# A change to a kernel

A Trainium2 kernel in raw Bass. Each change is traced through the code before it is run; then its result is given, and at the end why.

## The inputs

From the reference program:

~~~python
D_MODEL = 1024
BATCH = 1
SEQ = 128
DEPTH = 1
DEC_BATCH = 1
DEC_SEQ = 512
PAST_LEN = 128
F32 = jnp.float32
GRID_W = 64
D_MIX = 512
A_HEADS = 8
A_HD = 64
A_LORA_W = 64
A_LORA_A = 64
A_LORA_G = 128
B_HEADS = 8
B_HD = 64
WIN_R = 8
WIN_C = 16
C_GROUP = 16
C_GROUPS = D_MIX // C_GROUP
C_STATE = 64
N_EXPERTS = 64
TOP_K = 8
N_GROUPS = 8
TOPK_GROUPS = 4
D_EXPERT = 128
D_SHARED = 128
ROUTED_SCALE = 2.5
LN_EPS = 1e-5
GN_EPS = 64e-5
NEG = -1e30
Q_BLOCK = 128
DN_ALPHA = (2 * DEPTH) ** 0.25
DN_BETA = (8 * DEPTH) ** -0.25
A_COLS = 3 * D_MIX + 2 * A_LORA_W + 2 * A_LORA_A + A_LORA_G
IN_COLS = A_COLS + 3 * D_MIX + D_MIX + 3 * D_MODEL
kernel_name = 'hybrid_rwkv7_natten_s5_moe_diffusion_step'
~~~

The reference program's inputs, by name, type and shape:

~~~text
x_prompt: float32 [1, 128, 1024]
x_sample: float32 [1, 512, 1024]
c: float32 [1, 1024]
cache_na_k: float32 [1, 1, 8, 128, 64]
cache_na_v: float32 [1, 1, 8, 128, 64]
state_rwkv: float32 [1, 1, 2, 8, 64, 64]
state_s5_re: float32 [1, 1, 2, 32, 64]
state_s5_im: float32 [1, 1, 2, 32, 64]
c_ctx: float32 [1024]
w_ada: float32 [1, 1024, 6144]
b_ada: float32 [1, 6144]
w_in: float32 [1, 1024, 7040]
rwkv_mu: float32 [1, 1920]
rwkv_w0: float32 [1, 2, 512]
rwkv_w2: float32 [1, 2, 64, 512]
rwkv_a0: float32 [1, 2, 512]
rwkv_a2: float32 [1, 2, 64, 512]
rwkv_g2: float32 [1, 128, 512]
rwkv_kk: float32 [1, 512]
rwkv_ka: float32 [1, 512]
rwkv_rk: float32 [1, 512]
rwkv_gn_g: float32 [1, 512]
rwkv_gn_b: float32 [1, 512]
na_rpb: float32 [1, 8, 15, 31]
s5_a_re: float32 [1, 2, 32, 64]
s5_a_im: float32 [1, 2, 32, 64]
s5_log_dt: float32 [1, 2, 32]
s5_b_re: float32 [1, 32, 64, 16]
s5_b_im: float32 [1, 32, 64, 16]
s5_c_re: float32 [1, 32, 16, 64]
s5_c_im: float32 [1, 32, 16, 64]
s5_d: float32 [1, 512]
s5_w_glu: float32 [1, 512, 512]
s5_b_glu: float32 [1, 512]
w_branch: float32 [1, 3, 512, 1024]
w_out: float32 [1, 1024, 1024]
ln1_g: float32 [1, 1024]
ln1_b: float32 [1, 1024]
router_w: float32 [1, 1024, 64]
router_bias: float32 [1, 64]
exp_w_gate: float32 [1, 64, 1024, 128]
exp_w_up: float32 [1, 64, 1024, 128]
exp_w_down: float32 [1, 64, 128, 1024]
sh_w_gate: float32 [1, 1024, 128]
sh_w_up: float32 [1, 1024, 128]
sh_w_down: float32 [1, 128, 1024]
ln2_g: float32 [1, 1024]
ln2_b: float32 [1, 1024]
~~~

## The kernel

This version passes the check below. Parts that the changes do not touch are left out, as marked.

~~~python
import itertools
from contextlib import ExitStack
import concourse.bass as bass
from concourse import mybir
from concourse.alu_op_type import AluOpType as ALU
F32 = mybir.dt.float32
F32R = mybir.dt.float32r
I32 = mybir.dt.int32
U32 = mybir.dt.uint32
ACT = mybir.ActivationFunctionType
AX = mybir.AxisListType
ds = bass.ds
P = 128
D = 1024
KT = D // P
TS, TP = 512, 128
N = TS + TP
NT = N // P
MIX = 512
MT = MIX // P
HEADS, HD = 8, 64
ACOLS = 3 * MIX + 2 * 64 + 2 * 64 + 128
RT = ACOLS // P
QCOL, KCOL, VCOL, UCOL, GCOL = ACOLS, ACOLS + MIX, ACOLS + 2 * MIX, ACOLS + 3 * MIX, ACOLS + 4 * MIX
# ... lines 25 to 30 left out
E_N, E_F, TOPK = 64, 128, 8
# ... lines 32 to 58 left out
def ts512(j):
    return ds(j * 512, 512)
# ... lines 61 to 63 left out
G_N, G_CH, G_ST = 32, 16, 64
# ... lines 65 to 69 left out
ROUND = 12582912.0
# ... lines 71 to 74 left out
ZCOLS = ([t * P for t in ZA] + [KCOL + q * P for q in range(MT)] + [QCOL + q * P for q in range(MT)]
# ... lines 76 to 92 left out
def s5_cmul(eng, link, out_re, out_im, xr, xi, yr, yi, t, negate_im=False):
# ... lines 94 to 106 left out
def front_phase(nc, m, a):
    with ExitStack() as ctx:
        def sb(name, shape, dt=F32):
            return ctx.enter_context(nc.sbuf_tensor(name, shape, dt))
        def pb(name, shape):
            return ctx.enter_context(nc.psum_tensor(name, shape, F32))
# ... lines 113 to 128 left out
        def s5b(name, shape):
            return s5c.enter_context(nc.sbuf_tensor(name, shape, F32))
# ... lines 131 to 211 left out
        with nc.Block() as block:
            @block.sync
            def _(sp):
                def tile_in(i):
                    if i < NZ:
                        col = ZCOLS[i]
                    else:
                        col = VCOL + (i % 4) * P
# ... lines 220 to 377 left out
            def _(pe):
                mm, turn = nc.tensor.matmul, nc.tensor.transpose
# ... lines 380 to 396 left out
                def ada_late(tau):
                    for j in LATE_TAU.get(tau, ()):
# ... lines 399 to 403 left out
                        for b in range(2):
                            for c in range(2):
                                col = 2 * (16 + j - 1 + b) + c
# ... lines 407 to 418 left out
                def local(i, d, j4):
# ... lines 420 to 422 left out
                    for j in range(4):
                        jj = 4 * j4 + j
                        for c in range(2):
                            for e in range(2):
                                pr = slice(e * G_ST, (e + 1) * G_ST)
# ... lines 428 to 440 left out
                def lora_mm(n):
                    kind, f, d = lora(n)
                    wt, tile = (w2, LW_T) if kind == 0 else (a2, LA_T)
                    pr = slice(d * HD, (d + 1) * HD)
# ... lines 445 to 549 left out
            def _(act):
# ... lines 551 to 601 left out
                def rooted(f):
                    act.wait_ge(m.r_n_mm, f + 1)
                    if f >= 2:
                        act.wait_ge(m.r_kkn, f - 1)
                    A(rn[:, f % 2, 0:TS], px[0][:], ACT.Sqrt)
                    A(rn[:, f % 2, TS:N], px[1][:, 0:TP], ACT.Sqrt).then_inc(m.r_rt, 1)
# ... lines 608 to 875 left out
def s5_scan(nc, m, a):
    NSL = 2 * NC
    with ExitStack() as ctx:
        def sb(name, shape):
            return ctx.enter_context(nc.sbuf_tensor(name, shape, F32))
# ... lines 881 to 890 left out
        def pb(name, shape):
            return ctx.enter_context(nc.psum_tensor(name, shape, F32))
# ... lines 893 to 907 left out
        with nc.Block() as block:
# ... lines 909 to 967 left out
            def _(act):
# ... lines 969 to 976 left out
                for n in range(16):
                    c, d, j4 = n // 8, n // 4 % 2, n % 4
                    act.wait_ge(m.s_zz_mm, n + 1)
                    nc.scalar.activation(zz[:, c, 4 * j4:4 * j4 + 4, d * NC:(d + 1) * NC], ps_z[:, n % 4, :, 0:NC],
                                         ACT.Identity).then_inc(m.s_zz_sb, 1)
# ... lines 982 to 1020 left out
        with nc.Block() as block:
# ... lines 1022 to 1034 left out
            def _(pe):
                nc.tensor.transpose(ps_g[0:G_ST, 0, 0:P], fin[:].rearrange("p c d j -> p (c d j)"), m.ident[:]).then_inc(m.s_fin_mm, 1)
                pe.wait_ge(m.s_lt, 80)
                def outputs(j4):
# ... lines 1039 to 1045 left out
                    for j in range(4):
                        for d in range(2):
                            for c in range(2):
                                for e in range(2):
                                    pr = slice(e * G_ST, (e + 1) * G_ST)
# ... lines 1051 to 1106 left out
            def _(act):
                def evict(j4):
                    act.wait_ge(m.s_y5_mm, 2 * j4 + 2)
                    nc.scalar.activation(by_token(j4, 1), y_out(j4, 1), ACT.Identity).then_inc(m.s_wt_sb, 1)
# ... lines 1111 to 1134 left out
def rwkv_phase(nc, m, a):
    with ExitStack() as ctx:
        def sb(name, shape):
            return ctx.enter_context(nc.sbuf_tensor(name, shape, F32))
# ... lines 1139 to 1201 left out
def attention_lane(nc, m, a, ctx):
# ... lines 1203 to 1205 left out
    def sb(name, shape):
        return ctx.enter_context(nc.sbuf_tensor(name, shape, F32))
# ... lines 1208 to 1286 left out
    def pe_lane(pe):
# ... lines 1288 to 1297 left out
        for h in range(HEADS):
# ... lines 1299 to 1301 left out
            for i in range(NT):
# ... lines 1303 to 1317 left out
                nc.tensor.transpose(ps_y[:, 0:P], p_sb[:, TS:TS + P], m.ident[:]).then_inc(m.n_tr, 1)
# ... lines 1319 to 1339 left out
        V = nc.vector
# ... lines 1341 to 1382 left out
    def act_lane(act):
        A = nc.scalar.activation
        for o in range(HSLOTS):
            yield
        def out(h, i):
# ... lines 1388 to 1390 left out
            A(y_tok[:, i, h * HD:(h + 1) * HD], ps_y[:, P:P + HD], ACT.Identity, scale=rinv[:]).then_inc(m.n_o, 1)
        for h in range(HEADS):
            for i in range(NT):
# ... lines 1394 to 1401 left out
                if i < QT:
# ... lines 1403 to 1405 left out
                    A(pT[:, 0:TS], ps_x[:], ACT.Identity).then_inc(m.n_pA, 1)
# ... lines 1407 to 1410 left out
def rwkv_units(nc, m, a):
# ... lines 1412 to 1414 left out
    with ExitStack() as ctx:
        def sb(name, shape):
            return ctx.enter_context(nc.sbuf_tensor(name, shape, F32))
# ... lines 1418 to 1434 left out
        bank = [banks[:, i] for i in range(4)]
# ... lines 1436 to 1457 left out
        with nc.Block() as block:
# ... lines 1459 to 1480 left out
            def _(pe):
                mm = nc.tensor.matmul
# ... lines 1483 to 1608 left out
            def _(dve):
                V = nc.vector
                fill = Lane(t_dve(dve), iter(()))
                def scans(n):
# ... lines 1613 to 1619 left out
                    V.tensor_tensor(dm[:], cs[:], cs[:, :, P // 2 - 1:P // 2].to_broadcast([P, MT, P]), ALU.subtract).then_inc(m.c_cs, 1)
                    dve.wait_ge(m.c_cs, n * 2 + 2)
                    V.tensor_tensor(dp[:], dm[:], sig[:], ALU.subtract).then_inc(m.c_d, 1)
                def sums(n):
                    dve.wait_ge(m.c_y, n * 2 + 2)
                    V.tensor_reduce(mv[:, 0], ys[:], AX.X, ALU.add).then_inc(m.c_sum, 1)
                    dve.wait_ge(m.c_sum, n + 1)
                    V.tensor_scalar(mv[:, 1], mv[:, 0], 1.0 / HD, None, ALU.mult).then_inc(m.c_mu, 1)
                def squares(n):
                    dve.wait_ge(m.c_sq, n + 1)
                    V.tensor_reduce(mv[:, 2], yq[:], AX.X, ALU.add).then_inc(m.c_sqs, 1)
# ... lines 1631 to 1707 left out
            def _(act):
# ... lines 1709 to 1730 left out
                for n in range(UNITS):
                    act.wait_ge(m.c_gr, n * 10 + 2)
                    for b in half:
                        A(lo[b], banks[b, 0:2, :, b], ACT.Identity).then_inc(m.c_L, 1)
                    rows, cols = coupling(n % 2)
                    A(lc[rows], banks[rows, 0:2, :, cols], ACT.Identity).then_inc(m.c_L, 1)
# ... lines 1737 to 1740 left out
                    for b, out in ((2, ktok), (3, btok)):
                        act.wait_ge(m.c_kb_mm, n * 2 + b - 1)
                        A(out[:], bank[b][:].rearrange("p q c -> p (q c)"), ACT.Identity).then_inc(m.c_kb, 1)
                    fill(FILL_TURNED[1])
                    for j in range(LJ):
                        for g in range(2):
# ... lines 1747 to 1749 left out
                            A(gg[b, g], bank[g][b, :, 0:HD], ACT.Identity).then_inc(m.c_gsb, 1)
                        if j == LJ - 1:
                            for e in range(2):
                                act.wait_ge(m.c_rh_mm, n * 2 + 2)
                                A(rhs[:, e], bank[2 + e][:, :, 0:HD], ACT.Identity).then_inc(m.c_rh, 1)
# ... lines 1755 to 1763 left out
                    A(un[:], u_ps, ACT.Identity, scale=-1.0).then_inc(m.c_un, 1)
# ... lines 1765 to 1767 left out
                    for e in range(2):
                        act.wait_ge(m.c_y_mm, n * 2 + e + 1)
                        A(ys[:, e:HEADS:2, :], bank[2 + e][:, :, 0:HD], ACT.Identity).then_inc(m.c_y, 1)
# ... lines 1771 to 1774 left out
            def _(pool):
# ... lines 1776 to 1790 left out
                def centre(n):
                    pool.wait_ge(m.c_mu, n + 1)
                    G.tensor_tensor(ys[:], ys[:], mv[:, 1].unsqueeze(2).to_broadcast([P, HEADS, HD]), ALU.subtract).then_inc(m.c_yc, 1)
                def scaled(n):
# ... lines 1795 to 1797 left out
                    G.tensor_tensor(ys[:], ys[:], mv[:, 3].unsqueeze(2).to_broadcast([P, HEADS, HD]), ALU.mult).then_inc(m.c_nrm, 1)
# ... lines 1799 to 1835 left out
def rwkv_finish(nc, m, a):
    with ExitStack() as ctx:
        def sb(name, shape):
            return ctx.enter_context(nc.sbuf_tensor(name, shape, F32))
# ... lines 1840 to 1846 left out
        ps_t = ctx.enter_context(nc.psum_tensor("ps_ft", [P, 2, 512], F32))
# ... lines 1848 to 1850 left out
        with nc.Block() as block:
            @block.sync
            def _(sp):
                sp.dma_start(g2[:], a["rwkv_g2"]).then_inc(m.f_w, 16)
                sp.dma_start(gg_[:], a["rwkv_gn_g"].partition_broadcast(P)).then_inc(m.f_gn, 16)
                sp.dma_start(gb[:], a["rwkv_gn_b"].partition_broadcast(P)).then_inc(m.f_gn, 16)
# ... lines 1857 to 1881 left out
            def _(pool):
                for t in range(NT):
                    if t >= 2:
                        pool.wait_ge(m.f_y, t - 1)
                    nc.gpsimd.tensor_tensor(bv[:, t % 2], m.vt[:, t].rearrange("p (h v) -> p h v", h=HEADS),
                                            m.bon[:, t].unsqueeze(2).to_broadcast([P, HEADS, HD]), ALU.mult).then_inc(m.f_bv, 1)
# ... lines 1888 to 1901 left out
            def _(act):
                for d in range(2):
                    act.wait_ge(m.f_s_mm, d + 1)
                    nc.scalar.activation(so[:, d].rearrange("v h k -> v (h k)"), ps_s[0:HD, d, :], ACT.Identity).then_inc(m.f_s, 1)
                for t in range(NT):
                    act.wait_ge(m.f_t_mm, t + 1)
                    nc.scalar.activation(ya[:, :, t * P:(t + 1) * P], ps_t[:, t % 2, :].rearrange("p (q c) -> p q c", q=MT),
                                         ACT.Identity).then_inc(m.f_t, 1)
# ... lines 1910 to 1913 left out
def merge_phase(nc, m, a):
    FT = D // P
    NH = N // 2
    ORDER = [(n, f) for n in (1, 2, 0) for f in range(FT)]
    LAST = len(ORDER)
    mT = m.mT
    with ExitStack() as c2:
        def sb2(name, shape, dt=F32):
# ... lines 1922 to 1928 stand in the diff
        gs = h2_flat[:, 4 * MIX:4 * MIX + 4 * N].rearrange("p (r n) -> p r n", r=4)
        pb_0, pb_1 = (c2.enter_context(nc.psum_tensor(x, [P, 2, 512], F32)) for x in ("ps_b0", "ps_b1"))
        (m.g_y0, m.g_y1, m.g_y2, m.g_w0, m.g_w1, m.g_w2, m.g_w3, m.g_s0, m.g_s1, m.g_s2, m.g_s3, m.g_yhi, m.g_ylo, m.g_whi,
         m.g_wlo, m.g_b_mm, m.g_pr, m.g_sum, m.o_w, m.o_x, m.o_g) = sems(
            nc, m, "g_y0 g_y1 g_y2 g_w0 g_w1 g_w2 g_w3 g_s0 g_s1 g_s2 g_s3 g_yhi g_ylo g_whi g_wlo g_b_mm g_pr g_sum "
            "o_w o_x o_g")
# ... lines 1935 to 1938 left out
        with nc.Block() as block:
            @block.sync
            def _(sp):
                for t, (n, f) in enumerate(ORDER):
# ... lines 1943 to 1953 left out
                    if t % 3 == 2:
                        sp.dma_start(m.wo[:, t // 3], w_out[:, t // 3]).then_inc(m.o_w, 16)
# ... lines 1956 to 1978 left out
            def _(act):
                A = nc.scalar.activation
                def rounded(t):
# ... lines 1982 to 1984 left out
                    A(w_hi[:, t % 2], w[:, t % 4], ACT.Identity).then_inc(m.g_whi, 1)
                def branch(b):
                    act.wait_ge(y_land[b], 16)
                    if b == 2:
                        act.wait_ge(m.g_b_mm, FT)
                    A(y_hi[:, b % 2], y_in[:, b % 2], ACT.Identity).then_inc(m.g_yhi, 1)
# ... lines 1991 to 1998 stand in the diff
                    if t + 1 < LAST:
                        rounded(t + 1)
                    if t % FT == FT - 3 and t // FT < 2:
                        branch(t // FT + 1)
                act.dma_start(m.x1[:, 0:NT - 1], a["x_sample"].rearrange("(t p) d -> p t d", p=P)).then_inc(m.o_x, 16)
                act.dma_start(m.x1[:, NT - 1], a["x_prompt"]).then_inc(m.o_x, 16)
            @block.vector
            def _(dve):
# ... lines 2007 to 2011 left out
                for t, (n, f) in enumerate(ORDER):
# ... lines 2013 to 2020 left out
                    if t >= FT:
                        dve.wait_ge(m.g_pr, t + 1)
                        V.tensor_tensor(mT[:, f], mT[:, f], pr[:, b], ALU.add).then_inc(m.g_sum, 1)
# ... lines 2024 to 2033 left out
JOBS = (N * TOPK + E_N * (SLOTS - 1)) // SLOTS + 1
JG = 4
GROUPS = (JOBS + JG - 1) // JG
JCOLS = JG * GROUPS + JG
def residual_router_phase(nc, m, a):
    FT = D // P
    GE = E_N // EGROUPS
    mT = m.mT
    SELECT = ((0, 2), (2, 4), (4, 5))
# ... lines 2043 to 2050 stand in the diff
        m8 = sb("ro_m8", [P, NT, EGROUPS, 8])
        top, gates, slot = m.top, m.gates, m.slot
        grp, rank = sb("ro_grp", [P, NT, EGROUPS]), sb("ro_rank", [P, NT, EGROUPS])
        gt, eq = sb("ro_gt", [P, NT, EGROUPS, EGROUPS]), sb("ro_eq", [P, NT, EGROUPS, EGROUPS])
        low = sb("ro_low", [P, EGROUPS, EGROUPS])
        sm = sb("ro_sum", [P, NT])
        before, ones = sb("ro_before", [P, P]), sb("ro_ones", [P, P])
        col_i, tok_i = sb("ro_coli", [P, P], I32), sb("ro_toki", [P, NT * TOPK + 1], I32)
        col, tok = sb("ro_col", [P, P]), sb("ro_tok", [P, NT * TOPK + 1])
        cnt, nb, end, start = (sb(x, [P, E_N]) for x in ("ro_cnt", "ro_nb", "ro_end", "ro_start"))
        pl, job, place = (sb(x, [P, NT, TOPK]) for x in ("ro_pl", "ro_job", "ro_place"))
        hot_p = wo[:].rearrange("p k c -> p (k c)")[:, 0:NT * TOPK * P].rearrange("p (q c) -> p q c", q=NT * TOPK)
        hot_j = mT[:].rearrange("p k n -> p (k n)")[:, 0:NT * TOPK * JCOLS].rearrange("p (q c) -> p q c", q=NT * TOPK)
        je = sb("ro_je", [P, 2])
        wg, wu, wd = sb("sh_wg", [P, KT, E_F]), sb("sh_wu", [P, KT, E_F]), sb("sh_wd", [P, D])
        sg, hu, hh = sb("sh_sg", [P, N]), sb("sh_hu", [P, N]), sb("sh_hh", [P, N])
        ps_o = ctx.enter_context(nc.psum_tensor("ps_mo", [P, 2, D], F32))
# ... lines 2068 to 2085 stand in the diff
                sp.dma_start(wu[:], a["sh_w_up"].rearrange("(k p) f -> p k f", p=P)).then_inc(m.u_w, 16)
                sp.dma_start(wd[:], a["sh_w_down"]).then_inc(m.u_wd, 16)
                for t in range(NT):
                    sp.wait_ge(m.o_h2, t + 1)
                    sp.dma_start(m.h2_dram[t * P:(t + 1) * P, :], h2[:, t % 2]).then_inc(m.o_hw[t % 2], 16)
                sp.wait_ge(m.o_hw[0], 16 * ((NT + 1) // 2))
                sp.wait_ge(m.o_hw[1], 16 * (NT // 2))
            @block.gpsimd
            def _(pool):
# ... lines 2095 to 2099 left out
                G.iota(tok_i[:, 0:NT * TOPK].rearrange("p (t j) -> p t j", t=NT), pattern=[[TOPK * P, NT], [1, TOPK]], base=1,
                       channel_multiplier=TOPK)
                G.iota(tok_i[:, NT * TOPK:], pattern=[[0, 1]], base=0, channel_multiplier=1).then_inc(m.t_iota, 1)
                pool.wait_ge(m.t_iota, 1)
                G.affine_select(out=low[:], in_=low[:], compare_op=ALU.is_ge, fill=0.0, base=-1,
                                pattern=[[1, EGROUPS], [-1, EGROUPS]], channel_multiplier=0)
                G.affine_select(out=before[:], in_=before[:], compare_op=ALU.is_ge, fill=0.0, base=-1,
# ... lines 2107 to 2112 stand in the diff
                    G.tensor_tensor(x, x, lng[:], ALU.mult).then_inc(m.o_pl, 1)
                    pool.wait_ge(m.o_pl, t + 1)
                    G.tensor_tensor(x, x, lnb[:], ALU.add).then_inc(m.o_ln, 1)
                for c, sl in enumerate(halves):
# ... lines 2117 to 2122 stand in the diff
                def project(t):
                    if t >= 2:
                        pe.wait_ge(m.o_tp, t - 1)
                    for h in range(2):
                        for k in range(FT):
                            last = mm(ps_o[:, t % 2, ts512(h)], mT[:, k, t * P:(t + 1) * P], wo[:, k, ts512(h)],
                                      start=(k == 0), stop=(k == FT - 1))
                    last.then_inc(m.o_mm, 1)
                def turn(t):
                    pe.wait_ge(m.o_h2, t + 1)
                    for h in range(2):
                        if t:
                            pe.wait_ge(m.o_ht, 2 * t + h - 1)
                        for k in range(4):
                            last = nc.tensor.transpose(ps_t[:, h, k * P:(k + 1) * P],
                                                       h2[:, t % 2, (4 * h + k) * P:(4 * h + k + 1) * P], m.ident[:])
                        last.then_inc(m.o_t_mm, 1)
                def logits(t):
                    if t == 0:
                        pe.wait_ge(m.t_w, 16)
                    pe.wait_ge(m.o_ht, 2 * t + 2)
# ... lines 2144 to 2157 stand in the diff
                    if t:
                        turn(t - 1)
# ... lines 2160 to 2169 stand in the diff
                        mm(ps_c[:, t, :], ones[:], chosen[:, u, :], start=(u == 0), stop=False)
                    mm(ps_c[:, t, :], before[:], chosen[:, t, :], start=(t == 0), stop=True)
# ... lines 2172 to 2193 stand in the diff
                def rooted(t):
                    act.wait_ge(m.o_sqv, t + 1)
                    A(mv[:, t, 3:4], mv[:, t, 2:3], ACT.Sqrt).then_inc(m.o_sq, 1)
                def turned(t):
                    for h in range(2):
                        act.wait_ge(m.o_t_mm, 2 * t + h + 1)
                        A(m.h2T[:, 4 * h:4 * h + 4, t * P:(t + 1) * P], ps_t[:, h].rearrange("p (k c) -> p k c", k=4),
                          ACT.Identity).then_inc(m.o_ht, 1)
                def scored(t0, t1):
                    act.wait_ge(m.t_mm, t1)
                    A(sc[:, t0:t1], ps[:, t0:t1], ACT.Sigmoid).then_inc(m.t_sc, 1)
                for t in range(NT):
                    rooted(t)
                    if t:
                        turned(t - 1)
                    if t == 3:
                        scored(0, 2)
                scored(2, 4)
                turned(NT - 1)
                scored(4, 5)
                for c, sl in enumerate(halves):
# ... lines 2215 to 2229 stand in the diff
                    dve.wait_ge(m.o_mm, t + 1)
                    V.tensor_tensor(tp[:, t % 2], ps_o[:, t % 2], g1[:, c], ALU.mult).then_inc(m.o_tp, 1)
                    dve.wait_ge(m.o_tp, t + 1)
                    link(V.scalar_tensor_tensor(x, x, ALPHA, tp[:, t % 2], ALU.mult, ALU.add))
                    norm_stats(V, dve, link, m, x, st[:, t], mv[:, t], m.o_sqv, m.o_sq, t)
                    V.tensor_scalar(x, x, mv[:, t, 0:1], mv[:, t, 3:4], ALU.subtract, ALU.mult).then_inc(m.o_nrm, 1)
                def modulate(t):
                    c = t // (NT - 1)
                    dve.wait_ge(m.o_ln, t + 1)
                    if t >= 2:
                        dve.wait_ge(m.o_t_mm, 2 * t - 2)
                        dve.wait_ge(m.o_hw[t % 2], 16 * (t // 2))
                    link(V.tensor_tensor(h2[:, t % 2], m.x1[:, t], s2[:, c], ALU.mult))
                    V.tensor_tensor(h2[:, t % 2], h2[:, t % 2], b2[:, c], ALU.add).then_inc(m.o_h2, 1)
                def select(i):
                    t0, t1 = SELECT[i]
                    n, T = t1 - t0, slice(t0, t1)
                    dve.wait_ge(m.t_sc, i + 1)
                    if i == 0:
                        dve.wait_ge(m.t_b, 16)
                        dve.wait_ge(m.t_const, 1)
                    link(V.tensor_tensor(sel[:, T], sc[:, T], rb[:].unsqueeze(1).to_broadcast([P, n, E_N]), ALU.add))
                    for t in range(t0, t1):
                        for g in range(EGROUPS):
                            last = V.max(m8[:, t, g], sel[:, t, g * GE:(g + 1) * GE])
                    link(last)
                    link(V.tensor_tensor(grp[:, T], m8[:, T, :, 0], m8[:, T, :, 1], ALU.add))
                    for t in range(t0, t1):
                        gj = grp[:, t].unsqueeze(1).to_broadcast([P, EGROUPS, EGROUPS])
                        gi = grp[:, t].unsqueeze(2).to_broadcast([P, EGROUPS, EGROUPS])
                        V.tensor_tensor(gt[:, t], gj, gi, ALU.is_gt)
                        last = V.tensor_tensor(eq[:, t], gj, gi, ALU.is_equal)
                    link(last)
                    link(V.tensor_tensor(eq[:, T], eq[:, T], low[:].unsqueeze(1).to_broadcast([P, n, EGROUPS, EGROUPS]), ALU.mult))
                    link(V.tensor_tensor(gt[:, T], gt[:, T], eq[:, T], ALU.add))
                    link(V.tensor_reduce(rank[:, T], gt[:, T], AX.X, ALU.add))
                    link(V.tensor_scalar(rank[:, T], rank[:, T], TOPG - 0.5, None, ALU.is_lt))
                    rk = rank[:, T].unsqueeze(3).to_broadcast([P, n, EGROUPS, GE])
                    s4 = sel[:, T].rearrange("p t (g e) -> p t g e", g=EGROUPS)
                    link(V.tensor_tensor(s4, s4, rk, ALU.mult))
                    link(V.tensor_scalar(rank[:, T], rank[:, T], -1.0, -NEG, ALU.add, ALU.mult))
                    link(V.tensor_tensor(s4, s4, rk, ALU.add))
                    for t in range(t0, t1):
                        last = V.max(top[:, t], sel[:, t])
                    link(last)
                    for t in range(t0, t1):
# ... lines 2276 to 2290 stand in the diff
                link(V.tensor_reduce(sm[:], gates[:], AX.X, ALU.add))
                link(V.reciprocal(sm[:], sm[:]))
                link(V.tensor_scalar(sm[:], sm[:], ROUTED_SCALE, None, ALU.mult))
                V.tensor_tensor(gates[:], gates[:], sm[:].unsqueeze(2).to_broadcast([P, NT, E_N]), ALU.mult)
                dve.wait_ge(m.t_cnt, 1)
                link(V.tensor_scalar(cnt[:], ps_c[:, NT, :], SLOTS / 2 - 0.5, 1.0 / SLOTS, ALU.add, ALU.mult))
                link(V.tensor_scalar(nb[:], cnt[:], ROUND, None, ALU.add))
                link(V.tensor_scalar(nb[:], nb[:], -ROUND, None, ALU.add))
# ... lines 2299 to 2304 stand in the diff
                    last = V.max(top[:, t], slot[:, t])
                link(last)
                link(V.tensor_scalar(pl[:], top[:], -SLOTS / 2 - 0.5, 1.0 / SLOTS, ALU.add, ALU.mult))
                link(V.tensor_scalar(job[:], pl[:], ROUND, None, ALU.add))
                link(V.tensor_scalar(job[:], job[:], -ROUND, None, ALU.add))
                link(V.scalar_tensor_tensor(place[:], job[:], -float(SLOTS), top[:], ALU.mult, ALU.add))
                link(V.tensor_scalar(place[:], place[:], -1.0, None, ALU.add))
                dve.wait_ge(m.o_mm, NT)
                for t in range(NT):
# ... lines 2314 to 2336 stand in the diff
            return ctx.enter_context(nc.sbuf_tensor(name, shape, dt))
# ... lines 2338 to 2344 stand in the diff
        scr = sb("me_scr", [P, 3])
        pick = sb("me_pick", [P, NT, TOPK, E_N])
        ps_x = ctx.enter_context(nc.psum_tensor("ps_jx", [P, 2, D], F32))
        ps_g, ps_u = (ctx.enter_context(nc.psum_tensor(x, [P, 512], F32)) for x in ("ps_jg", "ps_ju"))
        ps_d = ctx.enter_context(nc.psum_tensor("ps_jd", [P, D], F32))
        w_land, d_land, x_land = (sems(nc, m, " ".join(f"{x}{s}" for s in range(JG))) for x in ("j_w", "j_d", "j_x"))
# ... lines 2351 to 2355 left out
        def run(eng, group, more=0):
            end = eng.value_load(m.last_group[0:1, 0:1], min_val=0, max_val=GROUPS - 1)
# ... lines 2358 to 2363 left out
        with nc.Block() as block:
            @block.sync
            def _(sp):
                def group(i):
                    for s in range(JG):
                        n = i * JG + s
                        e = sp.value_load(m.jobs[0:1, ds(n, 1)], min_val=0, max_val=E_N - 1)
                        wait(sp, m.j_up, n - (JG - 1))
                        sp.dma_start(wg[:, s], gate_w[ds(e, 1)].rearrange("e p k f -> p (e k) f")).then_inc(w_land[s], 16)
                        sp.dma_start(wu[:, s], up_w[ds(e, 1)].rearrange("e p k f -> p (e k) f")).then_inc(w_land[s], 16)
                        wait(sp, m.j_dn, n - (JG - 1))
                        sp.dma_start(wd[:, s], a["exp_w_down"][ds(e, 1)].rearrange("e f d -> f (e d)")).then_inc(d_land[s], 16)
                run(sp, group)
            @block.gpsimd
            def _(pool):
# ... lines 2379 to 2381 left out
                def gather(s, n):
                    wait(pool, m.j_turn, n - (JG - 1))
# ... lines 2384 to 2387 left out
                    G.indirect_dma_start(xg[:, s], None, m.h2_dram, bass.IndirectOffsetOnAxis(ids[:, s:s + 1], axis=0),
                                         bounds_check=N - 1, oob_is_err=False).then_inc(x_land[s], 16)
                def scatter(i, s):
                    n, b = i * JG + s, s % 2
# ... lines 2392 to 2396 left out
                    absorb(1)
                    G.indirect_dma_start(m.yj_dram, bass.IndirectOffsetOnAxis(outs[:, b:b + 1], axis=0), yb[:, b], None,
                                         bounds_check=N * TOPK - 1, oob_is_err=False).then_inc(y_out[b], 16)
                def group(i):
                    for s in range(JG):
# ... lines 2402 to 2408 stand in the diff
                for s in range(JG):
                    pool.wait_ge(x_land[s], end * 16 + 32)
                for b in range(2):
                    pool.wait_ge(y_out[b], end * 32 + 32)
            @block.tensor
            def _(pe):
                mm = nc.tensor.matmul
                def turn(i, s, n):
                    pe.wait_ge(x_land[s], i * 16 + 16)
                    wait(pe, m.j_xt, n - 1)
                    for k in range(KT):
                        last = nc.tensor.transpose(ps_x[:, s % 2, k * P:(k + 1) * P], xg[:, s, k:D:KT], m.ident[:])
# ... lines 2421 to 2429 left out
                def down(i, s, n):
                    pe.wait_ge(d_land[s], i * 16 + 16)
                    pe.wait_ge(m.j_hh, n + 1)
                    wait(pe, m.j_y, n)
                    for h in range(2):
                        last = mm(ps_d[:, ts512(h)], hh[:], wd[:, s, ts512(h)], start=True, stop=True)
                    last.then_inc(m.j_dn, 1)
# ... lines 2437 to 2446 left out
                end = run(pe, group)
                down(end, JG - 1, end * JG + (JG - 1))
            @block.scalar
            def _(act):
                def turned(s, n):
                    act.wait_ge(m.j_turn, n + 1)
                    wait(act, m.j_up, n - 1)
                    nc.scalar.activation(xT[:, s], ps_x[:, s].rearrange("p (k c) -> p k c", k=KT), ACT.Identity).then_inc(m.j_xt, 1)
# ... lines 2455 to 2464 left out
                for c in range(2):
                    act.dma_start(m.g2[:, c], m.mods_dram[c, GATE2 * D:(GATE2 + 1) * D].partition_broadcast(P)).then_inc(m.j_vec, 16)
                act.dma_start(m.ln2g[:], a["ln2_g"].partition_broadcast(P)).then_inc(m.j_vec, 16)
                act.dma_start(m.ln2b[:], a["ln2_b"].partition_broadcast(P)).then_inc(m.j_vec, 16)
# ... lines 2469 to 2471 left out
            def _(dve):
                V = nc.vector
                def mul(n):
                    dve.wait_ge(m.j_sg, n + 1)
                    wait(dve, m.j_dn, n)
                    V.tensor_tensor(hh[:], sg[:], ps_u[:, 0:P], ALU.mult).then_inc(m.j_hh, 1)
# ... lines 2478 to 2498 left out
                end = run(dve, group)
                rows(end, JG - 1)
def combine_phase(nc, m, a):
    with ExitStack() as ctx:
        def sb(name, shape, dt=F32):
            return ctx.enter_context(nc.sbuf_tensor(name, shape, dt))
# ... lines 2505 to 2507 left out
        g2, lng, lnb = m.g2, m.ln2g, m.ln2b
# ... lines 2509 to 2516 left out
        with nc.Block() as block:
            @block.sync
            def _(sp):
                y_tok = m.yj_dram.rearrange("(t p j) d -> t p j d", p=P, j=TOPK)
                for q in range(2 * NT):
                    if q >= NR:
                        t, h = (q - NR) // 2, q % 2
                        sp.wait_ge(m.e_mm, 2 * t + h + 1)
                        if h:
                            sp.wait_ge(m.e_used, (t + 1) * (TOPK - BYPE))
                    sp.dma_start(rows[:, q % NR], y_tok[q // 2, :, (q % 2) * HALF:(q % 2 + 1) * HALF, :]).then_inc(m.e_land[q % NR], 16)
            @block.gpsimd
            def _(pool):
                def weights(t):
                    if t >= 2:
                        pool.wait_ge(m.e_mm, 2 * (t - 1))
                    nc.gpsimd.tensor_tensor(diag[:, t % 2], m.ident[:].unsqueeze(1).to_broadcast([P, BYPE, P]),
                                            m.gj[:, t, 0:BYPE].unsqueeze(2).to_broadcast([P, BYPE, P]), ALU.mult).then_inc(m.e_dg, 1)
                for t in range(2):
                    weights(t)
                for t in range(NT):
                    x = m.acc[:, t]
                    pool.wait_ge(m.e_nrm, t + 1)
                    nc.gpsimd.tensor_tensor(x, x, lng[:], ALU.mult).then_inc(m.e_pl, 1)
                    pool.wait_ge(m.e_pl, t + 1)
                    nc.gpsimd.tensor_tensor(x, x, lnb[:], ALU.add).then_inc(m.e_ln, 1)
                    pool.wait_ge(m.e_ln, t + 1)
                    o = a["y_prompt"] if t == NT - 1 else a["y_sample"][t * P:(t + 1) * P, :]
                    pool.dma_start(o, m.acc[:, t]).then_inc(m.e_out, 16)
# ... lines 2546 to 2569 left out
            def _(dve):
                V = nc.vector
                link = Chain(dve, m.e_dve)
                for t in range(NT):
# ... lines 2574 to 2580 left out
                    dve.wait_ge(m.e_used, (t + 1) * (TOPK - BYPE))
# ... lines 2582 to 2589 left out
def build(nc, a):
# ... lines 2591 to 2605 left out
    with ExitStack() as ctx:
        m.phase_sems = []
        def sb(stack, name, shape):
            return stack.enter_context(nc.sbuf_tensor(name, shape, F32))
        m.ident = sb(ctx, "ident", [P, P])
# ... lines 2611 to 2629 left out
        with ExitStack() as tail:
            m.x1 = sb(tail, "x1", [P, NT, D])
            m.mT = sb(tail, "mT", [P, D // P, N])
            m.h2T = sb(tail, "h2T", [P, KT, N])
            m.acc = sb(tail, "acc", [P, NT, D])
            m.gj = sb(tail, "gj", [P, NT, TOPK])
            m.slot, m.gates = sb(tail, "ro_slot", [P, NT, E_N]), sb(tail, "ro_gates", [P, NT, E_N])
# ... lines 2637 to 2646 stand in the diff
                residual_router_phase(nc, m, a)
            clear_sems(nc, m)
            m.g2 = sb(tail, "cb_g2", [P, 2, D])
            m.ln2g, m.ln2b = sb(tail, "cb_lng", [P, D]), sb(tail, "cb_lnb", [P, D])
            moe_phase(nc, m, a)
            clear_sems(nc, m)
            combine_phase(nc, m, a)
_INS = {
    "x_prompt": (TP, D), "x_sample": (TS, D), "c": (1, D), "cache_na_k": (HEADS, 128, HD),
    "cache_na_v": (HEADS, 128, HD), "state_rwkv": (2, HEADS, HD, HD), "state_s5_re": (2, 32, 64),
    "state_s5_im": (2, 32, 64), "c_ctx": (D,), "w_ada": (D, 6 * D), "b_ada": (6 * D,), "w_in": (D, GCOL + 3 * D),
# ... lines 2658 to 2685 left out
~~~

## The check

Each version is built for the chip and then run in the instruction-level simulator with its race detector on. The run must end, and the outputs must be finite and agree with the reference within bounds. A version can fail by a data race, a semaphore race, a deadlock, NaN or inf, wrong values, a read of memory that it has not written, or a refusal by the build. The simulator fills memory that was never written with NaN and refuses most reads of bytes that still belong to an earlier tile.

## Change 1, to the kernel above

~~~diff
--- before.py
+++ after.py
@@ -1922,7 +1922,7 @@
             return c2.enter_context(nc.sbuf_tensor(name, shape, dt))
         y_hi, y_lo = sb2("mg_yh", [P, 2, MT, N], F32R), sb2("mg_yl", [P, 2, MT, N], F32R)
         w_hi, w_lo = sb2("mg_wh", [P, 2, MT, P], F32R), sb2("mg_wl", [P, 2, MT, P], F32R)
-        pr = sb2("mg_pr", [P, 2, N])
+        pr = m.xg[:].rearrange("p s d -> p (s d)")[:, 0:2 * N].rearrange("p (b n) -> p b n", b=2)
         y_in = m.acc[:].rearrange("p t d -> p (t d)")[:, 0:2 * MT * N].rearrange("p (b k n) -> p b k n", b=2, k=MT)
         h2_flat = m.h2T[:].rearrange("p k n -> p (k n)")
         w = h2_flat[:, 0:4 * MIX].rearrange("p (r k c) -> p r k c", r=4, k=MT)
@@ -1991,8 +1991,6 @@
                 for row, which in ((m.g1, GATE1), (m.s2, SCALE2), (m.b2, SHIFT2)):
                     for c in range(2):
                         act.dma_start(row[:, c], m.mods_dram[c, which * D:(which + 1) * D].partition_broadcast(P)).then_inc(m.o_g, 16)
-                act.dma_start(m.lng[:], a["ln1_g"].partition_broadcast(P)).then_inc(m.o_g, 16)
-                act.dma_start(m.lnb[:], a["ln1_b"].partition_broadcast(P)).then_inc(m.o_g, 16)
                 rounded(0)
                 branch(0)
                 for t in range(LAST):
@@ -2043,8 +2041,9 @@
     with ExitStack() as ctx:
         def sb(name, shape, dt=F32):
             return ctx.enter_context(nc.sbuf_tensor(name, shape, dt))
-        wo, g1, s2, b2, lng, lnb = m.wo, m.g1, m.s2, m.b2, m.lng, m.lnb
-        h2, tp = sb("mg_h2", [P, 2, D]), sb("mg_tp", [P, 2, D])
+        wo, g1, s2, b2 = m.wo, m.g1, m.s2, m.b2
+        lng, lnb = sb("mg_lng", [P, D]), sb("mg_lnb", [P, D])
+        h2, tp = m.xg[:, 0:2], m.xg[:, 2:4]
         st, mv = sb("mg_st", [P, NT, 2, 6]), sb("mg_mv", [P, NT, 4])
         rw, rb = sb("ro_w", [P, KT, E_N]), sb("ro_b", [P, E_N])
         sc, sel, rep, chosen = (sb(x, [P, NT, E_N]) for x in ("ro_sc", "ro_sel", "ro_rep", "ro_ch"))
@@ -2068,18 +2067,20 @@
         ps_t = ctx.enter_context(nc.psum_tensor("ps_mtr", [P, 2, 512], F32))
         ps = ctx.enter_context(nc.psum_tensor("ps_ro", [P, NT, E_N], F32))
         ps_c = ctx.enter_context(nc.psum_tensor("ps_rc", [P, NT + 1, E_N], F32))
-        ps_j = ps_t[:, 0, :]
+        ps_j, ps_je = ps_t[:, 0, :], ps_t[:, 1, :]
         pg = {(0, 0): ps_o[:, 1, 0:TS], (1, 0): ps_o[:, 1, TS:2 * TS], (0, 1): ps_o[:, 0, 0:TP], (1, 1): ps_o[:, 0, TS:TS + TP]}
         halves = (slice(0, TS), slice(TS, N))
-        (m.o_h2, m.o_hw0, m.o_hw1, m.o_mm, m.o_dve, m.o_sq, m.o_nrm, m.o_ln, m.o_t_mm, m.o_ht, m.o_tp, m.o_pl, m.o_sqv,
+        (m.o_h2, m.o_hw0, m.o_hw1, m.o_mm, m.o_dve, m.o_sq, m.o_nrm, m.o_ln, m.o_t_mm, m.o_ht, m.o_tp, m.o_pl, m.o_sqv, m.o_lv,
          m.t_w, m.t_b, m.t_mm, m.t_sc, m.t_iota, m.t_const, m.t_dve, m.t_ch, m.t_cnt, m.t_hot, m.t_tid, m.t_je, m.t_row,
          m.u_w, m.u_wd, m.u_up, m.u_sg, m.u_hu, m.u_hh, m.u_dn, m.u_acc) = sems(
-            nc, m, "o_h2 o_hw0 o_hw1 o_mm o_dve o_sq o_nrm o_ln o_t_mm o_ht o_tp o_pl o_sqv t_w t_b t_mm t_sc t_iota t_const "
+            nc, m, "o_h2 o_hw0 o_hw1 o_mm o_dve o_sq o_nrm o_ln o_t_mm o_ht o_tp o_pl o_sqv o_lv t_w t_b t_mm t_sc t_iota t_const "
             "t_dve t_ch t_cnt t_hot t_tid t_je t_row u_w u_wd u_up u_sg u_hu u_hh u_dn u_acc")
         m.o_hw = [m.o_hw0, m.o_hw1]
         with nc.Block() as block:
             @block.sync
             def _(sp):
+                sp.dma_start(lng[:], a["ln1_g"].partition_broadcast(P)).then_inc(m.o_lv, 16)
+                sp.dma_start(lnb[:], a["ln1_b"].partition_broadcast(P)).then_inc(m.o_lv, 16)
                 sp.dma_start(rw[:], a["router_w"].rearrange("(k p) e -> p k e", p=P)).then_inc(m.t_w, 16)
                 sp.dma_start(rb[:], a["router_bias"].partition_broadcast(P)).then_inc(m.t_b, 16)
                 sp.dma_start(wg[:], a["sh_w_gate"].rearrange("(k p) f -> p k f", p=P)).then_inc(m.u_w, 16)
@@ -2107,6 +2108,7 @@
                                 pattern=[[1, P]], channel_multiplier=-1)
                 G.tensor_copy(col[:], col_i[:])
                 G.tensor_copy(tok[:], tok_i[:]).then_inc(m.t_const, 1)
+                pool.wait_ge(m.o_lv, 32)
                 for t in range(NT):
                     x = m.x1[:, t]
                     pool.wait_ge(m.o_nrm, t + 1)
@@ -2117,6 +2119,10 @@
                     pool.wait_ge(m.u_sg, c + 1)
                     pool.wait_ge(m.u_hu, c + 1)
                     G.tensor_tensor(hh[:, sl], sg[:, sl], hu[:, sl], ALU.mult).then_inc(m.u_hh, 1)
+                pool.wait_ge(m.o_t_mm, 2 * NT)
+                pool.wait_ge(m.o_hw[0], 16 * ((NT + 1) // 2))
+                pool.wait_ge(m.o_hw[1], 16 * (NT // 2))
+                G.memset(m.xg[:], 0.0)
             @block.tensor
             def _(pe):
                 mm = nc.tensor.matmul
@@ -2144,14 +2150,17 @@
                     for k in range(KT):
                         last = mm(ps[:, t, :], m.h2T[:, k, t * P:(t + 1) * P], rw[:, k, :], start=(k == 0), stop=(k == KT - 1))
                     last.then_inc(m.t_mm, 1)
-                def shared_up(c):
-                    if c == 0:
+                def shared_up(c, n):
+                    if c == 0 and n == 0:
                         pe.wait_ge(m.u_w, 32)
-                    pe.wait_ge(m.o_tp, NT - 1 + c)
-                    for n, w in ((0, wg), (1, wu)):
-                        for k in range(KT):
-                            last = mm(pg[n, c], w[:, k, :], m.h2T[:, k, halves[c]], start=(k == 0), stop=(k == KT - 1))
-                    last.then_inc(m.u_up, 1)
+                        pe.wait_ge(m.o_tp, NT - 1)
+                        pe.wait_ge(m.o_ht, 2 * NT - 2)
+                    if c == 1 and n == 0:
+                        pe.wait_ge(m.o_tp, NT)
+                    for k in range(KT):
+                        last = mm(pg[n, c], (wg, wu)[n][:, k, :], m.h2T[:, k, halves[c]], start=(k == 0), stop=(k == KT - 1))
+                    if n == 1:
+                        last.then_inc(m.u_up, 1)
                 pe.wait_ge(m.o_w, 16 * FT)
                 for t in range(NT):
                     project(t)
@@ -2160,10 +2169,10 @@
                     if t >= 2:
                         logits(t - 2)
                 logits(NT - 2)
-                shared_up(0)
+                shared_up(0, 0)
                 turn(NT - 1)
                 logits(NT - 1)
-                shared_up(1)
+                shared_up(0, 1)
                 pe.wait_ge(m.t_ch, len(SELECT))
                 for t in range(NT):
                     for u in range(t):
@@ -2172,22 +2181,36 @@
                 for u in range(NT):
                     last = mm(ps_c[:, NT, :], ones[:], chosen[:, u, :], start=(u == 0), stop=(u == NT - 1))
                 last.then_inc(m.t_cnt, 1)
-                pe.wait_ge(m.u_wd, 16)
-                pe.wait_ge(m.u_hh, 2)
-                for t in range(NT):
+                for n in range(2):
+                    shared_up(1, n)
+                pe.wait_ge(m.t_je, 1)
+                nc.tensor.transpose(ps_je[0:2, 0:P], je[:], m.ident[:]).then_inc(m.t_row, 1)
+                def down(t):
+                    if t == 0:
+                        pe.wait_ge(m.u_wd, 16)
+                        pe.wait_ge(m.u_hh, 1)
+                    if t == NT - 1:
+                        pe.wait_ge(m.u_hh, 2)
                     for h in range(2):
                         n = 2 * t + h
-                        if n >= 2:
-                            pe.wait_ge(m.u_acc, n - 1)
-                        mm(ps_o[:, 1, ts512(h)], hh[:, t * P:(t + 1) * P], wd[:, ts512(h)], start=True, stop=True).then_inc(m.u_dn, 1)
-                for t in range(NT):
+                        if n >= 4:
+                            pe.wait_ge(m.u_acc, n - 3)
+                        elif n == 2:
+                            pe.wait_ge(m.u_hu, 2)
+                        mm(ps_o[:, (t + 1) % 2, ts512(h)], hh[:, t * P:(t + 1) * P], wd[:, ts512(h)],
+                           start=True, stop=True).then_inc(m.u_dn, 1)
+                def placed(t):
                     pe.wait_ge(m.t_hot, t + 1)
                     for j in range(TOPK):
                         q = t * TOPK + j
                         last = mm(ps_j[:, 0:JCOLS], hot_p[:, q, :], hot_j[:, q, :], start=(q == 0), stop=(q == NT * TOPK - 1))
-                last.then_inc(m.t_tid, 1)
-                pe.wait_ge(m.t_je, 1)
-                nc.tensor.transpose(ps_j[0:2, P:2 * P], je[:], m.ident[:]).then_inc(m.t_row, 1)
+                    if t == NT - 1:
+                        last.then_inc(m.t_tid, 1)
+                down(0)
+                for t in range(1, NT):
+                    down(t)
+                    placed(t - 1)
+                placed(NT - 1)
             @block.scalar
             def _(act):
                 A = nc.scalar.activation
@@ -2215,15 +2238,16 @@
                     act.wait_ge(m.u_up, c + 1)
                     A(sg[:, sl], pg[0, c], ACT.Silu).then_inc(m.u_sg, 1)
                     A(hu[:, sl], pg[1, c], ACT.Identity).then_inc(m.u_hu, 1)
-                for n in range(2 * NT):
-                    act.wait_ge(m.u_dn, n + 1)
-                    A(m.acc[:, n // 2, ts512(n % 2)], ps_o[:, 1, ts512(n % 2)], ACT.Identity).then_inc(m.u_acc, 1)
+                for t in range(NT):
+                    for n in (2 * t, 2 * t + 1):
+                        act.wait_ge(m.u_dn, n + 1)
+                        A(m.acc[:, n // 2, ts512(n % 2)], ps_o[:, (n // 2 + 1) % 2, ts512(n % 2)], ACT.Identity).then_inc(m.u_acc, 1)
             @block.vector
             def _(dve):
                 V = nc.vector
                 link = Chain(dve, m.o_dve)
                 dve.wait_ge(m.o_x, 32)
-                dve.wait_ge(m.o_g, 128)
+                dve.wait_ge(m.o_g, 96)
                 link(V.tensor_scalar_add(s2[:], s2[:], 1.0))
                 def residual(t):
                     x, c = m.x1[:, t], t // (NT - 1)
@@ -2276,15 +2300,14 @@
                         last = V.match_replace(rep[:, t], top[:, t], sel[:, t], 3.0 * NEG)
                     link(last)
                     V.tensor_scalar(chosen[:, T], rep[:, T], 2.0 * NEG, None, ALU.is_lt).then_inc(m.t_ch, 1)
-                for t in range(NT - 1):
-                    residual(t)
+                for t in range(NT):
                     if t:
                         modulate(t - 1)
-                select(0)
-                residual(NT - 1)
-                modulate(NT - 2)
+                    if t == NT - 1:
+                        select(0)
+                    residual(t)
+                select(1)
                 modulate(NT - 1)
-                select(1)
                 select(2)
                 dve.wait_ge(m.t_ch, len(SELECT))
                 link(V.tensor_tensor(gates[:], chosen[:], sc[:], ALU.mult))
@@ -2299,6 +2322,14 @@
                 link(V.tensor_tensor_scan(end[:], ones[:, 0:E_N], nb[:], 0.0, ALU.mult, ALU.add))
                 link(V.tensor_tensor(start[:], end[:], nb[:], ALU.subtract))
                 link(V.tensor_scalar(start[:], start[:], float(SLOTS), 1.0, ALU.mult, ALU.add))
+                link(V.tensor_scalar(cnt[:], end[:], tok[:, NT * TOPK:], None, ALU.is_le))
+                link(V.tensor_reduce(je[:, 0:1], cnt[:], AX.X, ALU.add))
+                link(V.tensor_scalar(je[:, 0:1], je[:, 0:1], E_N - 1.0, None, ALU.min))
+                link(V.tensor_scalar(je[:, 1:2], end[:, E_N - 1:E_N], -0.5 - JG / 2, 1.0 / JG, ALU.add, ALU.mult))
+                link(V.tensor_scalar(je[:, 1:2], je[:, 1:2], ROUND, None, ALU.add))
+                V.tensor_scalar(je[:, 1:2], je[:, 1:2], -ROUND, None, ALU.add).then_inc(m.t_je, 1)
+                dve.wait_ge(m.t_je, 1)
+                V.tensor_copy(m.last_group[:], je[0:1, 1:2])
                 link(V.tensor_tensor(slot[:], ps_c[:, 0:NT, :], start[:].unsqueeze(1).to_broadcast([P, NT, E_N]), ALU.add))
                 link(V.tensor_tensor(slot[:], slot[:], chosen[:], ALU.mult))
                 for t in range(NT):
@@ -2314,23 +2345,15 @@
                     Q = slice(t * TOPK, (t + 1) * TOPK)
                     V.tensor_tensor(hot_p[:, Q, :], col[:].unsqueeze(1).to_broadcast([P, TOPK, P]),
                                     place[:, t, :].unsqueeze(2).to_broadcast([P, TOPK, P]), ALU.is_equal)
-                    link(V.tensor_tensor(hot_j[:, Q, :], col[:, 0:JCOLS].unsqueeze(1).to_broadcast([P, TOPK, JCOLS]),
-                                         job[:, t, :].unsqueeze(2).to_broadcast([P, TOPK, JCOLS]), ALU.is_equal))
-                    V.tensor_tensor(hot_j[:, Q, :], hot_j[:, Q, :], tok[:, Q].unsqueeze(2).to_broadcast([P, TOPK, JCOLS]),
-                                    ALU.mult).then_inc(m.t_hot, 1)
-                link(V.tensor_scalar(cnt[:], end[:], tok[:, NT * TOPK:], None, ALU.is_le))
-                link(V.tensor_reduce(je[:, 0:1], cnt[:], AX.X, ALU.add))
-                link(V.tensor_scalar(je[:, 0:1], je[:, 0:1], E_N - 1.0, None, ALU.min))
-                link(V.tensor_scalar(je[:, 1:2], end[:, E_N - 1:E_N], -0.5 - JG / 2, 1.0 / JG, ALU.add, ALU.mult))
-                link(V.tensor_scalar(je[:, 1:2], je[:, 1:2], ROUND, None, ALU.add))
-                V.tensor_scalar(je[:, 1:2], je[:, 1:2], -ROUND, None, ALU.add).then_inc(m.t_je, 1)
-                dve.wait_ge(m.t_je, 1)
-                V.tensor_copy(m.last_group[:], je[0:1, 1:2])
+                    for j in range(TOPK):
+                        q = t * TOPK + j
+                        last = V.tensor_scalar(hot_j[:, q, :], col[:, 0:JCOLS], job[:, t, j:j + 1], tok[:, q:q + 1], ALU.is_equal, ALU.mult)
+                    last.then_inc(m.t_hot, 1)
+                dve.wait_ge(m.t_row, 1)
+                V.tensor_copy(m.jobs[:], ps_je[0:1, 0:P])
                 dve.wait_ge(m.t_tid, 1)
-                dve.wait_ge(m.t_row, 1)
                 link(V.tensor_scalar(m.row[:], ps_j[:, 0:JCOLS], -1.0, None, ALU.add))
                 V.tensor_single_scalar(m.tid[:], m.row[:], 3, ALU.arith_shift_right)
-                V.tensor_copy(m.jobs[:], ps_j[0:1, P:2 * P])
 def moe_phase(nc, m, a):
     with ExitStack() as ctx:
         def sb(name, shape, dt=F32):
@@ -2338,7 +2361,7 @@
         wg, wu = sb("me_wg", [P, JG, KT, E_F]), sb("me_wu", [P, JG, KT, E_F])
         wd = sb("me_wd", [P, JG, D])
         ids, outs = sb("me_ids", [P, JG], I32), sb("me_outs", [P, 2], I32)
-        xg = sb("me_xg", [P, JG, D])
+        xg = m.xg
         xT = sb("me_xT", [P, 2, KT, P])
         sg, hh = sb("me_sg", [P, P]), sb("me_hh", [P, P])
         yb = sb("me_yb", [P, 2, D])
@@ -2402,7 +2425,6 @@
                         gather(s, i * JG + s)
                         if not (isinstance(i, int) and i == 0):
                             scatter(i - 1, s)
-                G.memset(xg[:], 0.0)
                 G.memset(scr[:], 0.0).then_inc(m.j_scr, 1)
                 pool.wait_ge(m.j_scr, 1)
                 end = run(pool, group, 1)
@@ -2637,10 +2659,10 @@
             m.top = sb(tail, "ro_top", [P, NT, 8])
             m.row, m.tid = (tail.enter_context(nc.sbuf_tensor(x, [P, JCOLS], I32)) for x in ("row", "tid"))
             m.jobs, m.last_group = (tail.enter_context(nc.sbuf_tensor(x, [1, w], I32)) for x, w in (("jobs", P), ("last_group", 1)))
+            m.xg = sb(tail, "me_xg", [P, JG, D])
             with ExitStack() as out:
                 m.wo = sb(out, "mg_wo", [P, D // P, D])
                 m.g1, m.s2, m.b2 = (sb(out, x, [P, 2, D]) for x in ("mg_g1", "mg_s2", "mg_b2"))
-                m.lng, m.lnb = sb(out, "mg_lng", [P, D]), sb(out, "mg_lnb", [P, D])
                 clear_sems(nc, m)
                 merge_phase(nc, m, a)
                 nc.all_engine_barrier()
~~~

### Trace

1. Hunks in order.
- Merge: `pr` becomes the first 1280 floats of `m.xg`. The two `lng`/`lnb` DMAs on `o_g` go.
- Router buffers: `h2, tp = m.xg[:, 0:2], m.xg[:, 2:4]`; local `lng`, `lnb`; new semaphore `o_lv`; `ps_je = ps_t[:, 1, :]`.
- SP loads `lng`/`lnb`. Pool waits `o_lv` 32 and ends with `G.memset(m.xg[:], 0.0)`.
- PE: `shared_up(c, n)` is split and moved; `down` alternates `ps_o` slots; `placed` is interleaved; the `je` transpose comes earlier.
- ACT: eviction reads slot `(n // 2 + 1) % 2`. DVE: `o_g` 96, a new residual/modulate/select order, `je` earlier, a new `hot_j` form, `jobs` from `ps_je`.
- MoE: `xg = m.xg`, memset removed. Build: `m.xg` in `tail`, `m.lng`/`m.lnb` removed.

2. Names and counts. The `sems` tuple has `m.o_sqv, m.o_lv, m.t_w` and the string has `o_sqv o_lv t_w`, so they align. `o_g` now gets 3 x 2 x 16 = 96, which matches the wait. `o_lv` gets two DMAs, and 32 is the full sum, so neither can be missing when Pool passes. These close.

3. Space. In the router, `out` loses 8192 B, `tail` gains 16384, and the phase loses 16384 for `h2`/`tp` and gains 8192: net 0. In merge the change is +16384 - 8192 - 5120 = +3072. Merge in bytes, taking 128 for the unprinted `SLOTS` (`JCOLS` 108): tail 81920 + 160 + 2560 + 160 + 864 + 516 + 16384 = 102564; `out` 32768 + 24576 = 57344; merge 40960 + 8192 = 49152; `ident` 512. The sum is 209572 against about 212,800. Lines 2611 to 2629 are left out, so the last 3,200 B or so cannot be assigned. Combine grows 16 KiB with its own buffers left out. No overflow follows from printed lines.

4. Who uses `m.xg`, and when? `pr` lives in merge, and `nc.all_engine_barrier()` follows that phase. `h2` is written by `modulate`, and read by `turn` and the SP DMAs. The memset waits `o_t_mm` 10 (all five turns), `o_hw[0]` 48 (t = 0, 2, 4) and `o_hw[1]` 32 (t = 1, 3). For `tp`, the last reader is the `scalar_tensor_tensor` of `residual(4)`, ahead of `o_nrm` 5, which Pool waited for in its loop. The memset follows every access. MoE's gather is in a later phase after `clear_sems`, whose body is left out; `m.tid`'s final write is likewise unsignalled and read across that same boundary.

5. `ps_o` banks: slot 0 is banks 0, 1 and slot 1 is banks 2, 3. `shared_up(0, 0)` writes bank 2 after `o_tp` 4, so `residual(3)` has read slot 1; `residual(4)` reads slot 0 only. Its columns 0:512 of `h2T` are there by `o_ht` 8. `shared_up(0, 1)` writes bank 3, then `u_up` 1. `shared_up(1, n)` writes banks 0 and 1 after `o_tp` 5; `logits(4)` already waited `o_ht` 10.

6. `down`. t = 0 writes slot 1 after `u_hh` 1, which follows `u_sg` 1 and `u_hu` 1, so ACT has read banks 2 and 3. t = 1, n = 2 waits `u_hu` 2; the Silu that reads bank 0 precedes it on ACT's strict FIFO. t = 2: n = 4 waits `u_acc` 1 and n = 5 waits 2, the same banks evicted from n = 0, 1. t = 4: n = 8 waits `u_acc` 5, after n = 4; `u_hh` 2 covers columns 512:640. ACT reads slot `(n // 2 + 1) % 2`, the one written. Closed.

7. Tail. `cnt` is rewritten after linked `nb` consumed it; `end` and `start` are linked. PE waits `t_je` 1, transposes into the second bank of `ps_t` and raises `t_row`; `t_cnt`, on which DVE depends, was raised before that wait. `jobs` reads that bank while `placed` writes the first bank. The new `tensor_scalar` has two [P, 1] fp32 pointer scalars, the same dtype as the Trainium skill's VectorE page requires, and gives `(col == job) * tok`. `t_hot` rises once per t, on the last of eight. `hot_p`/`hot_j` overwrite `wo`/`mT` only after `o_mm` 5. Closed.

8. Deadlock in the new DVE order: R0, M0, R1, M1, R2, M2, R3, M3, S0, R4, S1, M4, S2. M3 needs `o_ln` 4 (from R3) and `o_t_mm` 4, which is `turn(1)` after `project(2)`. S0 needs `scored(0, 2)`: `t_mm` 2 from `logits(1)`, `o_ht` 4. S1 needs `logits(3)`, which needs `turn(3)` (M3 done), and ACT's `rooted(4)`, whose R4 precedes S1. M4 needs `o_t_mm` 6 and `o_hw[0]` 32. No cycle.

9. What did the old order hold for bank `ps`? `ps` is [P, 5, 64] fp32, 1280 B, one bank. ACT's `scored(0, 2)` reads `ps[:, 0:2]` after `t_mm` 2. PE's next write there is `logits(2)` in loop trip t = 4, after `turn(3)`. Previously `turn(3)` waited `o_h2` 4 from `modulate(3)`, which followed `select(0)`, which waited `t_sc` 1. So `scored(0, 2)` was finished before `logits(2)`.

10. Now `modulate(3)` runs before `select(0)`. Is another edge left? `project(4)` waits `o_tp` 3. `turn(3)` waits `o_h2` 4 and `o_ht` 5 and 6. `logits(2)` waits `o_ht` 6, raised by `turned(2)`, which ACT issues just before `scored(0, 2)`. M3's waits reach ACT at the latest through `rooted(3)`, earlier still. `logits(2)` has no other wait. Nothing orders the ACT read of `ps[:, 0:2]` with the PE write of `ps[:, 2]`.

11. Does that matter with disjoint columns? The Trainium skill's PSUM page says a TensorE write and a ScalarE read in one bank and quadrant collide even on disjoint columns, and that the guard must be by bank. Both touch all 128 partitions. The usual timing separates them: after `rooted(3)`, M3 still needs two Pool passes over 1024 columns, while ACT needs only `turned(2)` first. The overlap is possible rather than certain, yet unordered.

12. Other pairs in that bank: `logits(3)` waits `o_ht` 8 from `turned(3)`, after `scored(0, 2)` on ACT. `logits(4)` waits `o_ht` 10, after `scored(2, 4)`. Both are ordered, so step 10 is the only gap.

13. Weighing: aliasing, counts, the rest of PSUM and progress close. The one fault is the lost edge through `select(0)`, leaving `logits(2)` against `scored(0, 2)` in one bank. A checker that judges order by bank should report a race; one that judges by bytes or by simulated overlap would let it through. The space in unseen lines is a lesser doubt. The forecast is a data race on PSUM.

Verdict before the run: it fails with a data race (chance of passing: 44 in 100).

### Result

The version failed with a data race.

~~~text
PsumBankConflict: PSUM bank conflict (core 0): PE WRITE(ps_ro) and the earlier Activation READ(ps_ro) both use PSUM bank 6, partitions 0-31, and nothing orders them: the earlier instruction is Activation instruction #686 and engine PE is only synchronized with Activation instructions through #685.
Prior Instruction I-14526 : ACT Activation wait:S[t_mm]>=2 out=[dt.float32@ro_sc_set:[[320, 128], [1, 128]]] in=[dt.float32@ps_ro_set:[[320, 128], [1, 128]], 0, 1, 0] func=ActivationFunctionType.Sigmoid  update:S[t_sc]++1
Current Instruction I-14342 :  PE Matmult wait:S[o_ht]>=6 out=[dt.float32@ps_ro_set+128:[[320, 128], [1, 64]]] in=[dt.float32@ro_w_set:[[512, 128], [1, 64]], dt.float32@h2T_set+256:[[5120, 128], [1, 128]]] start_tensor_calc=True stop_tensor_calc=False tile_size=(128, 128) tile_position=(0, 0) 
~~~

## Trying a fix

Steps 9 to 11 found this: PE's start matmul of `logits(2)`, at offset 128 of `ps_ro` after `o_ht` 6, against ACT's #686, `scored(0, 2)`, which raises `t_sc`, in bank 6. PE is synchronized only through #685. `logits(2)` must wait `t_sc` 1; step 12's pairs stay ordered.

~~~diff
--- before.py
+++ after.py
@@ -2148,4 +2148,6 @@
                         pe.wait_ge(m.t_w, 16)
                     pe.wait_ge(m.o_ht, 2 * t + 2)
+                    if t == 2:
+                        pe.wait_ge(m.t_sc, 1)
                     for k in range(KT):
                         last = mm(ps[:, t, :], m.h2T[:, k, t * P:(t + 1) * P], rw[:, k, :], start=(k == 0), stop=(k == KT - 1))
~~~

The Sigmoid raises `t_sc` on completion, so PE writes `ps[:, 2]` only after the bank has been read. It depends on `logits(1)` and `turn(2)`, both earlier on PE, so no cycle arises. Later `t_sc` increments follow the first on ACT, so the count is safe. The new DVE order is kept. The remaining risk is a fault this race hid, in the reordered tail, in the shared `m.xg`, or in unprinted lines. Chance of passing: 88 in 100.

The patched version passed the check.

The run confirms that one wait on PE orders the pair and that the fault hid no second one the check finds; the patched version was not run on a chip. The patch cures the fault, since the Sigmoid itself raises `t_sc`. It holds `logits(2)`, and what follows it on PE, until `scored(0, 2)` has completed. Putting `select(0)` back ahead of `modulate(3)` would also order them, but would take back part of the new DVE order.

## Why change 1 failed

The rule is the Trainium skill's, from its PSUM page: a PSUM bank is guarded by bank and quadrant, not by address. Before the change, the wait of `select(0)` on DVE, ahead of `modulate(3)` and so of `turn(3)`, kept the two apart.

A run on the chip can go wrong: such accesses collide at disjoint columns too, if they overlap in time. That overlap was not run.

The trace in hindsight. The forecast was right. Steps 9 and 10 decided it: they found the order that ran through `select(0)` and showed that no other edge was left. Step 11 brought in the rule by bank.

Step 3's space doubt is settled for the build: this version reached the race check, and the patched version, which changes no allocation, passed. Step 4 rested on the left-out body of `clear_sems`; the patched version keeps the shared `m.xg` and its memset, and the check accepted both. Step 12's finding of a single gap fits the patch, whose only new wait is the one at t = 2. Step 11's account of the usual timing is not run, and its words that ACT "needs only `turned(2)` first" leave out a wait: `scored(0, 2)` also waits `t_mm` 2, raised by `logits(1)`, which PE issues after `turn(2)`.

To carry over. When work on one engine is reordered, list the waits that the moved block carried for other engines, and check again each pair of accesses that the chain ordered: those that share bytes, and in PSUM those of two engines that share a bank and quadrant, disjoint columns included.
